# A change to a kernel

A Trainium2 kernel in raw Bass. Each change is traced through the code before it is run; then its result is given, and at the end why.

## The inputs

From the reference program:

~~~python
D_MODEL = 1024
BATCH = 1
SEQ = 256
DEPTH = 2
CTX_LEN = 256
GRID_W = 64
HEAD_DIM = 64
D_CONV = 256
CONV_W = 3
H_NA = 6
WIN_R_MAX = 8
WIN_C = 16
H_Q = 6
H_KV = 2
WINDOW = 128
BLK_Q = 128
ROPE_BASE = 10000.0
D_NA = H_NA * HEAD_DIM
D_SW = H_Q * HEAD_DIM
D_KV = H_KV * HEAD_DIM
D_MIX = D_CONV + D_NA + D_SW
N_BRANCH = 3
IN_COLS = 3 * D_CONV + 3 * D_NA + D_SW + 2 * D_KV + N_BRANCH * D_MODEL
N_GROUPS = 4
EXP_PER_GROUP = 8
N_EXPERTS = N_GROUPS * EXP_PER_GROUP
TOP_K = 2
D_EXPERT = 256
MOE_BLK = 256
EPS = 1e-6
NEG_INF = -1e30
kernel_name = "hybrid_conv_natten_swa_hmoe_dit"
_drawn_inputs = setup_inputs
def setup_inputs(seed: int = 0) -> dict:
    key = jax.random.key(seed)
    ks = jax.random.split(key, 26)
    f32 = jnp.float32
    def nrm(k, shape, scale):
        return jax.random.normal(k, shape, f32) * scale
    w_branch = jnp.concatenate([
        nrm(ks[12], (DEPTH, D_CONV, D_MODEL), D_CONV ** -0.5),
        nrm(ks[13], (DEPTH, D_NA, D_MODEL), D_NA ** -0.5),
        nrm(ks[14], (DEPTH, D_SW, D_MODEL), D_SW ** -0.5)], axis=1)
    return {
        "x": nrm(ks[0], (BATCH, SEQ, D_MODEL), 1.0),
        "c": nrm(ks[1], (BATCH, D_MODEL), 1.0),
        "ctx": nrm(ks[2], (BATCH, CTX_LEN, D_MODEL), 1.0),
        "c_ctx": nrm(ks[3], (D_MODEL,), 1.0),
        "w_mod": nrm(ks[4], (DEPTH, D_MODEL, 6 * D_MODEL), 0.5 * D_MODEL ** -0.5),
        "b_mod": nrm(ks[5], (DEPTH, 6 * D_MODEL), 0.02),
        "g_attn": 1.0 + nrm(ks[6], (DEPTH, D_MODEL), 0.05),
        "g_ffn": 1.0 + nrm(ks[7], (DEPTH, D_MODEL), 0.05),
        "w_in": nrm(ks[8], (DEPTH, D_MODEL, IN_COLS), D_MODEL ** -0.5),
        "conv_w": nrm(ks[9], (DEPTH, CONV_W, D_CONV), CONV_W ** -0.5),
        "rpb": nrm(ks[10], (DEPTH, H_NA, 2 * WIN_R_MAX - 1, 2 * WIN_C - 1), 0.1),
        "sinks": nrm(ks[11], (DEPTH, H_Q), 0.5),
        "w_branch": w_branch,
        "w_o": nrm(ks[15], (DEPTH, D_MODEL, D_MODEL), D_MODEL ** -0.5),
        "w_rg": nrm(ks[16], (DEPTH, D_MODEL, N_GROUPS), D_MODEL ** -0.5),
        "b_rg": nrm(ks[17], (DEPTH, N_GROUPS), 0.01),
        "w_re": nrm(ks[18], (DEPTH, D_MODEL, N_EXPERTS), D_MODEL ** -0.5),
        "b_re": nrm(ks[19], (DEPTH, N_EXPERTS), 0.01),
        "w_e_gate": nrm(ks[20], (DEPTH, N_EXPERTS, D_MODEL, D_EXPERT), D_MODEL ** -0.5),
        "w_e_up": nrm(ks[21], (DEPTH, N_EXPERTS, D_MODEL, D_EXPERT), D_MODEL ** -0.5),
        "w_e_down": nrm(ks[22], (DEPTH, N_EXPERTS, D_EXPERT, D_MODEL), D_EXPERT ** -0.5),
        "g_final": 1.0 + nrm(ks[23], (D_MODEL,), 0.05),
    }
def setup_inputs(seed=0):
    import zlib
    import numpy as np
    out = dict(_drawn_inputs(seed))
    spreads = {}
    factors = {'rpb': 23.741, 'sinks': 40.637, 'b_rg': 28.707, 'b_re': 7.946}
    for name, (base, spread) in spreads.items():
        noise = np.random.default_rng([zlib.crc32(name.encode()), seed]).standard_normal(out[name].shape)
        drawn = base * np.exp(spread * noise) if base else spread * noise
        out[name] = __import__('jax').numpy.asarray(drawn.astype(out[name].dtype))
    for name, factor in factors.items():
        out[name] = (out[name] * factor).astype(out[name].dtype)
    return out
~~~

## The kernel

This version passes the check below. Parts that the changes do not touch are left out, as marked.

~~~python
from contextlib import ExitStack
import numpy as np
import concourse.bass as bass
from concourse import mybir
P = 128
D = 1024
KD = D // P
SEQ, CTX, DEPTH = 256, 256, 2
NTOK = SEQ + CTX
GRID_W, HD, D_CONV, CONV_W = 64, 64, 256, 3
H_NA, WIN_R_MAX, WIN_C = 6, 8, 16
H_Q, H_KV, WINDOW = 6, 2, 128
# ... lines 13 to 19 left out
NG, EPG = 4, 8
NE = NG * EPG
NR = NG + NE
DE = 256
EPS = 1e-6
NEG = -1e30
# ... lines 26 to 29 left out
CW = 256
# ... lines 31 to 40 left out
CAP = 64
# ... lines 42 to 91 left out
MOD_ROUTE = [[(0, 5), (1, 1), (1, 0)], [(1, 5)]]
# ... lines 93 to 125 left out
STREAM = weight_stream()
# ... lines 127 to 180 left out
STEPS = [steps(l) for l in range(DEPTH)]
STEP0 = [0, len(STEPS[0])]
QT = [4, 2]
QN = [q * P for q in QT]
# ... lines 185 to 187 left out
def width(l, s):
    family, _, on_ctx = STEPS[l][s]
# ... lines 190 to 193 left out
def program(nc, t, out):
    ctx = ExitStack()
    with ctx:
# ... lines 197 to 202 left out
        def sem(name):
            return ctx.enter_context(nc.semaphore(name))
# ... lines 205 to 207 left out
        at, C = 0, {}
# ... lines 209 to 211 left out
        ident = C["ident"]
        ring = sb("ring", [P, SLOTS, KD * CW])
        X = sb("X", [P, 4, D])
# ... lines 215 to 219 left out
        arena_r, arena = rounded("arena", [P, 20, 512])
# ... lines 221 to 223 left out
        att_r, att = rounded("att", [P, 3 * 2 * 516 + 2048])
# ... lines 225 to 227 left out
        w_router = sb("w_router", [P, KD, NR])
        g_rows = sb("g_rows", [P, DEPTH, CW])
        f_mul = sb("f_mul", [P, KD, 2])
        f_add = sb("f_add", [P, KD, 2])
# ... lines 232 to 235 left out
        stat = sb("stat", [P, 24])
# ... lines 237 to 247 left out
        wts_got = sb("wts_got", [P, 2, 4])
# ... lines 249 to 251 left out
        def tile(n, k=1):
            return arena[:, n:n + k, :].rearrange("p a b -> p (a b)")
# ... lines 254 to 265 stand in the diff
        h_full = [arena[:, 8 + k, :] for k in range(KD)]
        xeT = [tile(4 * b, 4).rearrange("p (k s) -> p k s", k=KD) for b in range(2)]
        th_hi, th_lo = (h[:, :, :].rearrange("p k n -> p (k n)").rearrange("p (t d) -> p t d", t=4) for h in (h_hi, h_lo))
        sel = [att_r[:, 1320 + 1024 * b:2344 + 1024 * b].rearrange("p (t s) -> p t s", t=4) for b in range(2)]
        sel_one = att[:, 3368:4392].rearrange("p (t s) -> p t s", t=4)
        sel_spill = arena_r[:, 8, 0:4 * CAP].rearrange("p (t s) -> p t s", t=4)
        sel_spill_one = arena[:, 9, 0:4 * CAP].rearrange("p (t s) -> p t s", t=4)
# ... lines 273 to 287 left out
        S = [att[:, 1032 * b:1032 * b + 1032].rearrange("p (t c) -> p t c", t=2) for b in range(3)]
# ... lines 289 to 292 left out
        got = [[h[:, 2 * tt:2 * tt + 2, :].rearrange("p a b -> p (a b)") for h in (h_hi_f, h_lo_f)] for tt in range(4)]
# ... lines 294 to 296 left out
        pick = att[:, 0:256].rearrange("p (c t e) -> p c t e", c=2, t=4)
        prod = att[:, 256:512].rearrange("p (c t e) -> p c t e", c=2, t=4)
        both = att[:, 512:640].rearrange("p (t e) -> p t e", t=4)
        rank = att[:, 640:768].rearrange("p (t e) -> p t e", t=4)
        lem = att[:, 768:896].rearrange("p (t e) -> p t e", t=4)
# ... lines 302 to 308 stand in the diff
        consts_in = sem("consts_in")
        cond_in = sem("cond_in")
        x_in = [sem(f"x_in{tt}") for tt in range(4)]
# ... lines 312 to 321 stand in the diff
        f_rstd_ready = sem("f_rstd_ready")
        f_x_dve = sem("f_x_dve")
# ... lines 324 to 326 left out
        h_rows = sem("h_rows")
# ... lines 328 to 337 left out
        sq_done = sem("sq_done")
        ms_ready = sem("ms_ready")
        std_ready = sem("std_ready")
# ... lines 341 to 344 left out
        rstd_ready = sem("rstd_ready")
        xn_dve = sem("xn_dve")
# ... lines 347 to 353 stand in the diff
        unit_done = sem("unit_done")
        h_hi_ready = sem("h_hi_ready")
# ... lines 356 to 376 left out
        branch_done = sem("branch_done")
# ... lines 378 to 382 left out
        wo_done = sem("wo_done")
        upd_ready = sem("upd_ready")
        x_attn = sem("x_attn")
        x_moe = sem("x_moe")
        m_hi_ready = sem("m_hi_ready")
# ... lines 388 to 393 stand in the diff
        pick_ready = sem("pick_ready")
        rank_done = sem("rank_done")
        slots_ready = sem("slots_ready")
        meta_ready = sem("meta_ready")
        wts_ready = sem("wts_ready")
        yd_zero = sem("yd_zero")
        th_hi_ready = sem("th_hi_ready")
        th_lo_ready = sem("th_lo_ready")
# ... lines 402 to 420 left out
        got_in = [[sem(f"got_in{c}_{tt}") for tt in range(4)] for c in range(2)]
# ... lines 422 to 430 left out
        fin_ready = sem("fin_ready")
        stored = sem("stored")
# ... lines 433 to 439 left out
        def landed(eng, key, i=None):
# ... lines 441 to 444 left out
        MS0 = [0, 4, 5, 9, 10]
        HT_OF = [[(True, True)] * KD, [(k // 2 % 2 == 0, k // 2 % 2 == 1) for k in range(KD)]]
        def hT_count(l, k):
# ... lines 448 to 453 stand in the diff
        def mod_chunks(l, s):
# ... lines 455 to 477 left out
        X_BANK, H_BANK, G_BANK, U_BANK, Y_BANK = 0, 2, 3, 7, 4
        def stores(n, b):
            return 16 * ((n - b + 1) // 2 - (b if n > NPAIR else 0))
        SUM_BANKS = [slice(0, 3, 2), slice(4, 7, 2), slice(1, 4, 2), slice(5, 8, 2)]
# ... lines 482 to 496 left out
        def load_rev(eng, l, heads=range(H_NA)):
            for r in range(2):
                for h in heads:
                    off = ((l * H_NA + h) * RPB_R + 5 - r) * RPB_C - 48
                    src = bass.AP(t["rpb"].tensor, off, [[1, GRID_W], [RPB_C, 6], [1, GRID_W]])
                    dst = rev[r * GRID_W:(r + 1) * GRID_W, h * 384:(h + 1) * 384]
# ... lines 503 to 508 left out
        def _(sp):
# ... lines 510 to 517 left out
            def load(j, i=None, e=None):
                kind, l, c = STREAM[j]
                dst = chunk(STREAM[j])
# ... lines 521 to 645 left out
        def _(pool):
            seq = [0]
            def link(ins):
                seq[0] += 1
                ins.then_inc(pool_seq, 1)
                pool.wait_ge(pool_seq, seq[0])
# ... lines 652 to 662 left out
            def rows_out(l, sec):
                pool.wait_ge(mod_out, MOD_AT[(l, sec)] + 1)
                for s in range(2 - l):
                    pool.dma_start(mod_rows[l, sec, s].rearrange("(j n) -> j n", j=4), modr[s:P:32, l, sec, :])\
                        .then_inc(row_out[(l, sec)], 16)
            def rows_in(l, sec, dst, landing):
                pool.wait_ge(row_out[(l, sec)], 16 * (2 - l))
                for s in range(2 - l):
                    pool.dma_start(dst[s], mod_rows[l, sec, s].partition_broadcast(P)).then_inc(landing, 16)
# ... lines 672 to 690 left out
            def merge(l):
# ... lines 692 to 697 left out
                for pair in range(4):
# ... lines 699 to 703 left out
                    for half in range(2):
# ... lines 705 to 707 left out
                        pool.tensor_tensor(m, m, sig[4 + half][:, 0:n], ALU.add).then_inc(m_ready, 1)
# ... lines 709 to 727 left out
            def combine(l):
                for b in range(2):
                    pool.wait_ge(y_stored[b], stores(E0[l] + NPAIR - 1, b))
                pool.wait_ge(rows_done, l + 1)
                pool.wait_ge(slots_ready, l + 1)
                for tt in range(QT[l]):
                    for c in (0, 1) if l else (1, 0):
                        pool.indirect_dma_start(
                            out=got[tt][c], out_offset=None, in_=yd,
                            in_offset=bass.IndirectOffsetOnAxis(ap=slots_u[:, c, tt:tt + 1], axis=0))\
                            .then_inc(got_in[c][tt], 16)
# ... lines 739 to 744 left out
            for l in range(DEPTH):
                conv(l)
                rows_out(l, 2)
# ... lines 748 to 761 stand in the diff
                    rows_in(1, 5, gate_bc, gate_f_in[1])
                else:
# ... lines 764 to 766 left out
                combine(l)
# ... lines 768 to 770 left out
        def _(pe):
            mm, turn = nc.tensor.matmul, nc.tensor.transpose
# ... lines 773 to 785 left out
            def turn_h(l):
                pe.wait_ge(f_col_ready, 2 * (l + 1))
                for tt in range(QT[l]):
# ... lines 789 to 791 left out
                    for k in range(KD):
                        at = (k % 2) * SEQ + b * P
# ... lines 794 to 805 left out
            def columns(l, sec):
                bank, at = COL_BANK[(l, sec)]
# ... lines 808 to 813 left out
            def turn_xn(l, tt, ks):
# ... lines 815 to 819 left out
                for k in ks:
                    at = (k % 2) * SEQ + b * P
# ... lines 822 to 848 left out
            def project(l):
                def bank(o):
# ... lines 851 to 917 left out
            def attend(l, s):
# ... lines 919 to 924 left out
                for q in range(n):
                    for e in range(2):
                        family, h, _ = STEPS[l][s + e]
# ... lines 928 to 950 left out
            def merge(l):
# ... lines 952 to 954 left out
                def bank(pair, r):
# ... lines 956 to 963 left out
                for pair in range(4):
# ... lines 965 to 967 left out
                    for k in range(KD):
# ... lines 969 to 975 left out
                        for half in range(2):
# ... lines 977 to 980 left out
                            if k == BRANCH[b][-1]:
                                ins.then_inc(branch_done, 1)
                        if k != BRANCH[b][-1]:
                            ins.then_inc(unit_done, 1)
            def out_proj(l):
                for c in range(4):
# ... lines 987 to 992 left out
                    split_units(("wo", l, c), outs, val_sides, wo_done, (m_lo_ready, 8 * l) if c == 0 else None)
            def route(l):
                n = QN[l]
                for k in range(KD):
# ... lines 997 to 1018 stand in the diff
            def pick_x(l, picked, k, out):
                for tt in range(QT[l]):
                    for h in (th_hi, th_lo):
                        ins = mm(out, h[:, tt, k * P:(k + 1) * P], picked[:, tt, :],
                                 start=tt == 0 and h is th_hi, stop=tt == QT[l] - 1 and h is th_lo)
# ... lines 1024 to 1063 left out
                ins.then_inc(xe_turned, 1)
            def first_x(l):
                n = Q0[l]
                nt = QT[l]
                pe.wait_ge(sel_ready, n + 1)
                picked = sel[n % 2]
                for k in range(KD):
                    for key in MOD_ROUTE[l][1:]:
                        if k == ROUTE_BANK[key]:
                            pe.wait_ge(mod_out, MOD_AT[key] + 1)
                    for tt in range(nt):
                        if k == 0:
                            pe.wait_ge(th_hi_ready, QT0[l] + tt + 1)
                        mm(banks[:, k, 0:SEQ], th_hi[:, tt, k * P:(k + 1) * P], picked[:, tt, :], start=tt == 0, stop=False)
                for tt in range(nt):
                    pe.wait_ge(th_lo_ready, QT0[l] + tt + 1)
# ... lines 1080 to 1127 left out
            def own_sums(l):
                n = E0[l] + NPAIR - 1
                pe.wait_ge(own_t_ready, l + 1)
                for tt in range(QT[l]):
                    at = SUM_BANKS[tt]
# ... lines 1133 to 1184 left out
            def spill(l):
                pe.wait_ge(meta_ready, l + 1)
                n_spill = pe.value_load(meta[0:1, 0:1], min_val=0, max_val=SPILL[l])
                with pe.If(n_spill > 0):
                    pe.wait_ge(y_out, E0[l] + CHECKED)
                    pe.wait_ge(hid_ready, E0[l] + CHECKED + 1)
                    with pe.Fori(0, SPILL[l]) as b:
                        with pe.If(b < n_spill):
                            step = spill_step[l]
                            pe.wait_ge(step, b * 12 + 3)
                            for k in range(KD):
                                at = k % 4 * P
# ... lines 1197 to 1206 left out
                            down(spill_h, [[spill_d[:, 0:D], spill_d[:, D:2 * D]]]).then_inc(step, 1)
                    pe.wait_ge(step, n_spill * 12 + 2)
                    hold()
            for l in range(DEPTH):
# ... lines 1211 to 1234 left out
                for j2 in range(4):
                    mod(*MOD_ROUTE[l][0], j2)
                pe.wait_ge(upd_ready, 4 * (QT0[l] + QT[l]))
                ffn_columns(l)
# ... lines 1239 to 1248 stand in the diff
                experts(l)
        @block.scalar
        def _(act):
            seq = [0]
            fn = nc.scalar.activation
            def load_g():
                act.dma_start(g_bc, t["g_final"].partition_broadcast(P)).then_inc(g_in, 16)
# ... lines 1256 to 1260 left out
            fn(cond_s[:, :, :], cond[:, :, :], ACT.Silu).then_inc(cond_act, 1)
            def root_table():
                fn(stat[:, 16:17], ident[:, 0:1], ACT.Sqrt)
            def ffn_squares(l, c):
                for tt in range(QT[l]):
                    act.wait_ge(x_attn, 4 * QT0[l] + c * QT[l] + tt + 1)
                    at = slice(c * CW, (c + 1) * CW)
                    fn(htok[:, tt, at], X[:, tt, at], ACT.Square, accum_out=sq[:, 4 * tt + c:4 * tt + c + 1]).then_inc(f_sq_done, 1)
            def ffn_norm(l):
                m = 2 * l + 1
                act.wait_ge(ms_ready, MS0[m] + 1)
                fn(stat[:, 8:12], stat[:, 4:8], ACT.Sqrt).then_inc(std_ready, 1)
# ... lines 1273 to 1281 left out
                act.wait_ge(f_col_ready, 2 * (l + 1))
                for k in range(KD):
                    if HT_OF[l][k][0]:
                        act.wait_ge(h_turned, 2 * N0[m] + k // 2 + 1)
                        fn(hT[k][:, 0:SEQ], banks[:, k // 2 * 2, k % 2 * SEQ:(k % 2 + 1) * SEQ], ACT.Identity,
                           bias=f_add[:, k, 0:1], scale=f_mul[:, k, 0:1]).then_inc(hT_act, 1)
# ... lines 1288 to 1299 left out
            def begin(l):
                key = ("in", l, 0)
# ... lines 1302 to 1328 left out
            def project(l):
                begin(l)
                for ch in IN_ORDER:
                    if ch:
                        split_ahead(split_w, ("in", l, ch), ("in", l, IN_NEXT[ch]) if ch in IN_NEXT else None)
                    for o, (what, c, arg) in enumerate(OUTS[l]):
                        if by_act(o) and c == ch:
                            act.wait_ge(proj_done, l * N_OUT + o + 1)
                            dst, n = out_place(l, what, c, arg)
                            fn(dst, banks[:, o % 8, 0:n], ACT.Copy).then_inc(out_act, 1)
            def attention(l):
# ... lines 1340 to 1342 left out
                for s in range(n + 3):
# ... lines 1344 to 1369 left out
                    if s % 2 == 0 and 0 <= s - 4 < n:
# ... lines 1371 to 1374 left out
                        fn(arena[:, tn, q0:q0 + 2 * P], banks[:, O_BANK, 0:2 * P], ACT.Copy).then_inc(o_ready, 1)
            def gates(l):
                n = QN[l]
                fn(stat[:, 17:18], ident[:, 0:1], ACT.Sigmoid)
                for pair in range(4):
                    for r in range(6):
# ... lines 1381 to 1386 left out
                        fn(sig[r][:, 0:n], banks[:, (12 * pair + r) % 8, 0:n], ACT.Sigmoid).then_inc(sig_ready, 1)
                    if pair < 3:
                        split_ahead(split_w, ("branch", l, pair), AFTER[("branch", l, pair)])
                def merged_hi(q):
                    act.wait_ge(m_ready, 8 * l + q + 1)
                    fn(h_hi[:, q, 0:n], mT[:, q, 0:n], ACT.Copy).then_inc(m_hi_ready, 1)
# ... lines 1393 to 1407 left out
            def route(l):
                nt = QT[l]
                if l:
                    act.wait_ge(wo_done, 4 * (QT0[l] + nt))
                    for tt in range(nt):
                        act.wait_ge(f_x_act, QT0[l] + tt + 1)
# ... lines 1414 to 1432 stand in the diff
                    act.wait_ge(hid_ready, lin(i, n - 1, PPI))
                act.wait_ge(e_gate_done, lin(i, n + 1, PPI))
                fn(act_g[n % 2], banks[:, G_BANK, 0:DE], ACT.Silu).then_inc(silu_ready, 1)
            def take_y(l, p, i=None):
# ... lines 1437 to 1441 left out
                fn(y_sb[b], banks[:, Y_BANK:Y_BANK + 2, :].rearrange("p a b -> p (a b)"), ACT.Copy).then_inc(y_out, 1)
            def take_last(l):
# ... lines 1444 to 1447 left out
                fn(y_sb[b][:, 0:512], banks[:, Y_BANK, :], ACT.Copy).then_inc(y_half_out, 1)
                act.wait_ge(down_done, n + 1)
                fn(y_sb[b][:, 512:D], banks[:, Y_BANK + 1, :], ACT.Copy).then_inc(y_out, 1)
            def take_own(l):
                act.wait_ge(own_turned, l + 1)
                fn(own_t[:, 0:QN[l]], banks[:, X_BANK, 0:QN[l]], ACT.Copy).then_inc(own_t_ready, 1)
# ... lines 1454 to 1479 left out
            def spill(l):
# ... lines 1481 to 1483 left out
                with act.If(n_spill > 0):
# ... lines 1485 to 1488 left out
                    with act.Fori(0, SPILL[l]) as b:
                        with act.If(b < n_spill):
                            row = act.snap(b * CAP + LAST0)
                            act.wait_ge(step, b * 12 + 7)
                            fn(act_g[1][0:CAP, :], banks[0:CAP, G_BANK, 0:DE], ACT.Silu).then_inc(step, 1)
# ... lines 1494 to 1503 left out
            def weigh(l, tt):
                act.wait_ge(got_in[1][tt], 16)
                if tt == 0:
                    act.wait_ge(wts_ready, l + 1)
                fn(got[tt][1], got[tt][1], ACT.Copy, scale=wts_got[:, 1, tt:tt + 1]).then_inc(y_weighted, 1)
# ... lines 1509 to 1530 left out
                        scale_x(1, tt)
# ... lines 1532 to 1543 stand in the diff
            seq = [0]
            def link(ins):
                seq[0] += 1
                ins.then_inc(dve_seq, 1)
                dve.wait_ge(dve_seq, seq[0])
# ... lines 1549 to 1552 left out
            def mod_add(l, sec):
                n = MOD_AT[(l, sec)]
                if n == 0:
                    dve.wait_ge(bias_in, 16 * 2 * DEPTH)
                dve.wait_ge(mod_done, 4 * n + 4)
                dst = modr[:, l, sec, :]
                ins = v.tensor_tensor(dst, banks[:, mod_bank(l, sec), 0:CW], dst, ALU.add)
                if sec == 4:
                    link(ins)
# ... lines 1562 to 1572 stand in the diff
                    .then_inc(ms_ready, 1)
            def scale_x(l, tt):
                dve.wait_ge(std_ready, MS0[2 * l] + tt + 1)
                r = stat[:, 12 + tt:13 + tt]
                v.reciprocal(r, stat[:, 8 + tt:9 + tt]).then_inc(rstd_ready, 1)
                dve.wait_ge(rstd_ready, 4 * l + tt + 1)
                v.tensor_scalar(xn[tt][:, 0:512], X[:, tt, 0:512], r, None, ALU.mult).then_inc(xn_dve, 1)
            def columns(l, sec):
                bank, at = COL_BANK[(l, sec)]
# ... lines 1582 to 1592 left out
            def begin(l):
                key = ("in", l, 0)
# ... lines 1595 to 1607 left out
                for k in range(1, KD):
                    if k >= AHEAD:
                        split_w(key, k)
                    full(k)
                    rest_h(k - 1)
                rest_h(KD - 1)
# ... lines 1614 to 1629 stand in the diff
                                              X[:, tt, 0:512].rearrange("p (s k) -> p k s", k=KD), r, None, ALU.mult)
                    else:
                        ins = v.tensor_scalar(htok[:, tt, 0:512], X[:, tt, 0:512], r, None, ALU.mult)
                    ins.then_inc(f_x_dve, 1)
                dve.wait_ge(f_col_ready, 2 * (l + 1))
                for k in range(KD):
                    if HT_OF[l][k][1]:
                        n0 = 0 if l else SEQ
                        dve.wait_ge(h_turned, 2 * N0[m] + (0 if l else 4) + k // 2 + 1)
# ... lines 1639 to 1662 stand in the diff
                v.tensor_tensor(w_lo[:, u % AHEAD, :, :], chunk(key)[:, q * KU:(q + 1) * KU, :],
                                w_hi[:, u % AHEAD, :, :].bitcast(F32), ALU.subtract).then_inc(w_lo_ready, 1)
            def project(l):
                begin(l)
                for ch in IN_ORDER:
                    if ch:
                        split_ahead(split_w, ("in", l, ch), ("in", l, IN_NEXT[ch]) if ch in IN_NEXT else None)
                    for o, (what, c, arg) in enumerate(OUTS[l]):
                        if what in ("chan", "val") and c == ch and not by_act(o):
                            dve.wait_ge(proj_done, l * N_OUT + o + 1)
                            dst, n = out_place(l, what, c, arg)
                            v.tensor_copy(dst, banks[:, o % 8, 0:n]).then_inc(out_dve, 1)
# ... lines 1675 to 1756 left out
            def gates(l):
# ... lines 1758 to 1762 left out
                for pair in range(4):
# ... lines 1764 to 1772 left out
                    def product(r):
                        dve.wait_ge(branch_done, 24 * l + 6 * pair + r + 1)
# ... lines 1775 to 1798 left out
            def residual(l):
                dve.wait_ge(gate_a_in[l], 16 * (2 - l))
                for c in range(4):
                    split_ahead(split_w, ("wo", l, c), ("wo", l, c + 1) if c < 3 else None)
                    for tt in range(QT[l]):
                        r = c * QT[l] + tt
                        dve.wait_ge(wo_done, 4 * QT0[l] + r + 1)
                        if r >= 4:
                            dve.wait_ge(x_attn, 4 * QT0[l] + r - 3)
                        v.tensor_tensor(upd[r % 4], banks[:, r % 8, 0:CW], gate_bc[tt // 2][:, c * CW:(c + 1) * CW],
# ... lines 1809 to 1816 stand in the diff
                for tt in range(nt):
                    ins = v.max(top_g[:, tt, :], g8[:, tt, :])
                link(ins)
                for tt in range(nt):
                    v.max_index(idx_g[:, tt, :], top_g[:, tt, :], g8[:, tt, :])
                v.tensor_tensor(prod[:, 0, 0:nt, 0:8], g8[:, 0:nt, :], top_g[:, 0:nt, 0:1].to_broadcast([P, nt, 8]),
                                ALU.subtract).then_inc(router_exp_in, 1)
# ... lines 1824 to 1894 left out
            def place(l, later):
                nt = QT[l]
                ge = rt[:, 56:56 + 2 * nt].rearrange("p (c t) -> p c t", c=2)
                def picked(dst, table):
                    link(v.tensor_tensor(prod[:, 0, 0:nt, :], pick[:, 0, 0:nt, :], table, ALU.mult))
                    link(v.tensor_tensor(prod[:, 1, 0:nt, :], pick[:, 1, 0:nt, :], table, ALU.mult))
                    link(v.tensor_reduce(dst, prod[:, :, 0:nt, :], AX.X, ALU.add))
                def small(n):
                    return rt[:, n:n + 2 * nt].rearrange("p (c t) -> p c t", c=2)
                rr, s0, s1 = small(32), small(40), small(48)
                if not later:
# ... lines 1906 to 1915 stand in the diff
                    select(l, 0)
                    return
                over = prod[:, :, :, :].rearrange("p a b c -> p (a b c)")[:, 0:NE * (NBK - 1)]\
                    .rearrange("p (e m) -> p e m", e=NE)
                link(v.tensor_tensor(over, cnt[:, 0:NE].unsqueeze(2).to_broadcast([P, NE, NBK - 1]),
                                     C["thr"].unsqueeze(1).to_broadcast([P, NE, NBK - 1]), ALU.is_gt))
                nx, xin, alt = (cnt[:, q * NE:(q + 1) * NE] for q in (1, 2, 3))
                link(v.tensor_reduce(nx, over, AX.X, ALU.add))
                link(v.tensor_tensor_scan(xin, C["ones"][:, 0:NE], nx, 0.0, ALU.mult, ALU.add))
# ... lines 1925 to 1937 left out
            def row_list(l):
                for half in range(2):
                    at = slice(half * CAP, half * CAP + CAP)
                    ins = v.tensor_scalar(rows_f[at, :], cnt[at, half:NE:2], C["in_half"][at, 0:1], None, ALU.is_gt)
                link(ins)
                link(v.scalar_tensor_tensor(rows_f[:, :], rows_f[:, :], -float(NO_ROW), C["row_out"], ALU.mult, ALU.add))
# ... lines 1944 to 1959 left out
            def take_xT(l, d, q, i=None):
# ... lines 1961 to 1964 left out
                if d == 0:
                    at = [banks[:, 2 * q + kk, 0:SEQ] for kk in range(2)]
                else:
                    at = [banks[:, X_BANK + q % 2, kk * SEQ:(kk + 1) * SEQ] for kk in range(2)]
# ... lines 1969 to 2052 left out
            def spill(l):
# ... lines 2054 to 2057 left out
                with dve.If(n_spill > 0):
                    with dve.Fori(0, SPILL[l]) as b:
                        with dve.If(b < n_spill):
# ... lines 2061 to 2069 left out
                            else:
                                for k in range(KD):
                                    at = k % 4 * P
# ... lines 2073 to 2082 left out
                            if l:
                                dve.wait_ge(spill_out[1], b * 16 + 16)
# ... lines 2085 to 2100 stand in the diff
                    dve.wait_ge(y_weighted, tt + 1)
                    dve.wait_ge(got_in[0][tt], 16)
                    v.scalar_tensor_tensor(y0, y0, wts_got[:, 0, tt:tt + 1], y1, ALU.mult, ALU.add).then_inc(y_summed, 1)
                gathered(0)
                gathered(1)
                add_own(0, 0)
                gathered(2)
                add_own(0, 1)
                gathered(3)
                add_own(0, 2)
                add_own(0, 3)
            def add_own(l, tt):
                x = X[:, tt, :]
                halves = [(slice(512 * half, 512 * half + 512), banks[:, SUM_BANKS[tt], :][:, half, :]) for half in range(2)]
                dve.wait_ge(own_sum_done, QT0[l] + tt + 1)
                if l:
                    for at, total in halves:
                        ins = v.tensor_tensor(x[:, at], total, x[:, at], ALU.add)
                    ins.then_inc(x_moe, 1)
                    return
                u = got[tt][1]
                for at, total in halves:
                    ins = v.tensor_tensor(u[:, at], total, gate_bc[tt // 2][:, at], ALU.mult)
                ins.then_inc(y_gated, 1)
                if tt:
                    mean_square(1, tt - 1)
                dve.wait_ge(y_gated, tt + 1)
                v.tensor_tensor(x, x, u, ALU.add).then_inc(x_moe, 1)
                if tt:
                    scale_x(1, tt - 1)
            for l in range(DEPTH):
                if l == 0:
# ... lines 2133 to 2136 left out
                    mod_add(0, 1)
                    columns(0, 1)
                    mod_add(0, 0)
                    columns(0, 0)
                project(l)
# ... lines 2142 to 2175 stand in the diff
    import concourse.bacc as bacc
    from concourse.bass_utils import run_bass_kernel_spmd
# ... lines 2178 to 2188 left out
~~~

## The check

Each version is built for the chip and then run in the instruction-level simulator with its race detector on. The run must end, and the outputs must be finite and agree with the reference within bounds. A version can fail by a data race, a semaphore race, a deadlock, NaN or inf, wrong values, a read of memory that it has not written, or a refusal by the build. The simulator fills memory that was never written with NaN and refuses most reads of bytes that still belong to an earlier tile.

## Change 1, to the kernel above

~~~diff
--- before.py
+++ after.py
@@ -254,12 +254,10 @@
         vals = arena[:, 16:20, :]
         htok = arena[:, 12:20, :].rearrange("p (t a) b -> p t (a b)", a=2)
         mT = arena[:, 12:20, :]
-        hT = [att[:, NTOK * k:NTOK * (k + 1)] for k in range(KD)]
+        hT = [arena[:, k, :] for k in range(KD)]
         col_mul = sb("col_mul", [P, KD, 2])
         col_add = sb("col_add", [P, KD, 2])
         g_col = sb("g_col", [P, DEPTH, KD])
-        mod_scale = [tile(0, 2), tile(4, 2)]
-        mod_shift = [tile(2, 2), tile(6, 2)]
         gate_bc = [gate_t[:, s, :] for s in range(2)]
         g_bc = tile(10, 2)
         xn = [tile(2 * tt, 2) for tt in range(4)]
@@ -302,7 +300,7 @@
         cnt = att[:, 896:1024]
         lg = att[:, 1024:1024 + 4 * NR].rearrange("p (t e) -> p t e", t=4)
         g8 = att[:, 1280:1312].rearrange("p (t e) -> p t e", t=4)
-        lgT = att[0:NR, 3072:3072 + NTOK]
+        lgT = [att[p0:p0 + NR, 3072:3072 + NTOK] for p0 in (0, 64)]
         rope_t = att[:, 2304:2304 + 4 * SEQ].rearrange("p (a b) -> p a b", a=4)
         upd = [att[:, 3072:3328], att[:, 3328:3584], att[:, 3584:3840], att[:, 3840:4096]]
         banks = ctx.enter_context(nc.psum_tensor("banks", [P, 8, 512], F32))
@@ -312,10 +310,9 @@
         small_in = [sem(f"small_in{l}") for l in range(DEPTH)]
         bias_in = sem("bias_in")
         g_rows_in = sem("g_rows_in")
-        row_out = {key: sem(f"row_out{key[0]}_{key[1]}") for key in ((0, 2), (0, 4), (0, 3), (0, 5), (1, 2), (1, 5))}
+        row_out = {key: sem(f"row_out{key[0]}_{key[1]}") for key in ((0, 2), (0, 5), (1, 2), (1, 5))}
         gate_a_in = [sem(f"gate_a_in{l}") for l in range(DEPTH)]
         gate_f_in = [sem(f"gate_f_in{l}") for l in range(DEPTH)]
-        ffn_rows_in = sem("ffn_rows_in")
         f_cols_done = sem("f_cols_done")
         f_col_ready = sem("f_col_ready")
         f_sq_done = sem("f_sq_done")
@@ -347,7 +344,6 @@
         xn_act = sem("xn_act")
         h_full_act = sem("h_full_act")
         h_full_dve = sem("h_full_dve")
-        h_scaled = sem("h_scaled")
         h_turned = sem("h_turned")
         w_hi_ready = sem("w_hi_ready")
         w_lo_ready = sem("w_lo_ready")
@@ -388,6 +384,7 @@
         m_lo_ready = sem("m_lo_ready")
         lgT_done = sem("lgT_done")
         lgT_out = sem("lgT_out")
+        lgT_out_dve = sem("lgT_out_dve")
         lg_done = sem("lg_done")
         router_exp_in = sem("router_exp_in")
         router_exp = sem("router_exp")
@@ -448,6 +445,7 @@
             return tuple(sum(x[e] for x in HT_OF[l][:k + 1]) + (KD if l else 0) for e in range(2))
         COL_BANK = {(0, 1): (7, 0), (0, 0): (7, 0), (1, 1): (6, 0), (1, 0): (6, 2 * KD)}
         MOD_BANK, O_BANK = 7, 6
+        ROW_BANKS = [(4, 5), (3, 0), (4, 5), (3, 0)]
         ROUTE_BANK = {(0, 5): 0, (1, 1): 7, (1, 0): 6, (1, 5): 0}
         def mod_bank(l, sec):
             return ROUTE_BANK.get((l, sec), MOD_BANK)
@@ -748,14 +746,7 @@
                 if l:
                     pool.wait_ge(y_gated, QT0[1])
                 rows_in(l, 2, gate_bc, gate_a_in[l])
-                if l == 0:
-                    rows_out(0, 4)
-                    rows_out(0, 3)
                 merge(l)
-                if l == 0:
-                    pool.wait_ge(branch_done, 24)
-                    rows_in(0, 4, mod_scale, ffn_rows_in)
-                    rows_in(0, 3, mod_shift, ffn_rows_in)
                 residual(l)
                 rows_out(l, 5)
                 if l:
@@ -997,22 +988,33 @@
                     act_n, dve_n = hT_count(l, max(k, 1))
                     pe.wait_ge(hT_act, act_n)
                     pe.wait_ge(hT_dve, dve_n)
-                    ins = mm(banks[0:NR, 0, 0:n], w_router[:, k, :], hT[k][:, 0:n], start=k == 0, stop=k == KD - 1)
+                    p0 = k % 2 * 64
+                    ins = mm(banks[p0:p0 + NR, 0, 0:n], w_router[:, k, :], hT[k][:, 0:n], start=k < 2, stop=k >= KD - 2)
                 ins.then_inc(lgT_done, 1)
                 pe.wait_ge(lgT_out, l + 1)
-                hold()
+                pe.wait_ge(lgT_out_dve, l + 1)
                 for tt in range(QT[l]):
-                    ins = turn(banks[:, 2, tt * NR:(tt + 1) * NR], lgT[:, tt * P:(tt + 1) * P], ident[0:NR, 0:NR])
+                    for half, p0 in enumerate((0, 64)):
+                        ins = mm(banks[:, 2, tt * NR:(tt + 1) * NR], lgT[half][:, tt * P:(tt + 1) * P],
+                                 ident[p0:p0 + NR, p0:p0 + NR], start=half == 0, stop=half == 1)
                 ins.then_inc(lg_done, 1)
+            def turn_rows(tiles):
+                for tt in tiles:
+                    if tt >= 2:
+                        pe.wait_ge(th_hi_ready, tt - 1)
+                    for k in range(KD):
+                        ins = turn(banks[:, ROW_BANKS[tt][k // 4], k % 4 * P:(k % 4 + 1) * P], hT[k][:, tt * P:(tt + 1) * P], ident)
+                    ins.then_inc(h_rows, 1)
             def ranks(l):
                 pe.wait_ge(pick_ready, l + 1)
                 nt = QT[l]
                 pairs = both[:, 0:nt, :].rearrange("p t e -> p (t e)")
                 mm(banks[:, 1, 0:nt * NE], C["upper"], pairs, start=True, stop=nt == 1)
                 for u in range(1, nt):
-                    mm(banks[:, 1, u * NE:nt * NE], C["ones"], pairs[:, 0:(nt - u) * NE], start=False, stop=u == nt - 1)
+                    ins = mm(banks[:, 1, u * NE:nt * NE], C["ones"], pairs[:, 0:(nt - u) * NE], start=False, stop=u == nt - 1)
+                ins.then_inc(rank_done, 1)
                 for u in range(nt):
-                    ins = mm(banks[:, 1, 4 * NE:5 * NE], C["ones"], both[:, u, :], start=u == 0, stop=u == nt - 1)
+                    ins = mm(banks[:, 2, 8 * NE:9 * NE], C["ones"], both[:, u, :], start=u == 0, stop=u == nt - 1)
                 ins.then_inc(rank_done, 1)
             def hold():
                 pe.nop().then_inc(pe_held, 1)
@@ -1239,10 +1241,14 @@
                 pe.wait_ge(mod_out, MOD_AT[MOD_ROUTE[l][0]] + 1)
                 turn_h(l)
                 route(l)
+                if l == 0:
+                    turn_rows((0, 1))
                 for k, sec in MOD_ROUTE[l][1:2]:
                     for j2 in range(4):
                         mod(k, sec, j2)
                 ranks(l)
+                if l == 0:
+                    turn_rows((2, 3))
                 for k, sec in MOD_ROUTE[l][2:]:
                     for j2 in range(4):
                         mod(k, sec, j2)
@@ -1414,19 +1420,20 @@
                         act.wait_ge(f_x_dve, QT0[l] + tt + 1)
                         fn(th_hi[:, tt, :], htok[:, tt, :], ACT.Copy).then_inc(th_hi_ready, 1)
                 act.wait_ge(lgT_done, l + 1)
-                fn(lgT[:, 0:QN[l]], banks[0:NR, 0, 0:QN[l]], ACT.Copy).then_inc(lgT_out, 1)
+                fn(lgT[0][:, 0:QN[l]], banks[0:NR, 0, 0:QN[l]], ACT.Copy).then_inc(lgT_out, 1)
                 for r, (dst, src) in enumerate((
                     (prod[:, 0, 0:nt, 0:8], prod[:, 0, 0:nt, 0:8]),
                     (rt[:, 16:16 + nt], rt[:, 12:12 + nt]),
                 )):
                     act.wait_ge(router_exp_in, 2 * l + r + 1)
                     fn(dst, src, ACT.Exp).then_inc(router_exp, 1)
-                if l == 0:
-                    act.wait_ge(wo_done, 4 * nt)
-                    for tt in range(nt):
-                        act.wait_ge(h_rows, tt + 1)
-                        fn(th_hi[:, tt, :].rearrange("p (k s) -> p k s", k=KD),
-                           htok[:, tt, :].rearrange("p (s k) -> p k s", k=KD), ACT.Copy).then_inc(th_hi_ready, 1)
+                    if l == 0:
+                        for tt in (2 * r, 2 * r + 1):
+                            act.wait_ge(h_rows, tt + 1)
+                            for dst in (htok[:, tt, :], th_hi[:, tt, :]):
+                                for half, b in enumerate(ROW_BANKS[tt]):
+                                    ins = fn(dst[:, half * 512:half * 512 + 512], banks[:, b, :], ACT.Copy)
+                            ins.then_inc(th_hi_ready, 1)
             def silu(l, p, i=None):
                 n = E0[l] + p
                 if n >= 2:
@@ -1532,12 +1539,15 @@
             for tt in range(2):
                 act.wait_ge(x_moe, QT0[1] + tt + 1)
                 fn(htok[:, tt, :], X[:, tt, :], ACT.Square, accum_out=stat[:, tt:tt + 1]).then_inc(sq_done, 1)
-            act.wait_ge(ms_ready, MS0[4] + 1)
-            fn(stat[:, 8:12], stat[:, 4:8], ACT.Sqrt).then_inc(std_ready, 1)
-            for tt in range(2):
-                act.wait_ge(fin_ready, tt + 1)
-                act.dma_start(out[0, tt * P:(tt + 1) * P, :], htok[:, tt, :]).then_inc(stored, 16)
-            act.wait_ge(stored, 32)
+                act.wait_ge(ms_ready, MS0[4] + tt + 1)
+                fn(stat[:, 8 + tt:9 + tt], stat[:, 4 + tt:5 + tt], ACT.Sqrt).then_inc(std_ready, 1)
+            act.wait_ge(fin_ready, 1)
+            act.dma_start(out[0, 0:P, :], htok[:, 0, :]).then_inc(stored, 16)
+            for half in range(2):
+                at = slice(512 * half, 512 * half + 512)
+                act.wait_ge(fin_ready, 2 + half)
+                act.dma_start(out[0, P:2 * P, at], htok[:, 1, at]).then_inc(stored, 16)
+            act.wait_ge(stored, 48)
         @block.vector
         def _(dve):
             v = nc.vector
@@ -1562,11 +1572,6 @@
                     dve.wait_ge(g_rows_in, 16 * 2 * DEPTH)
                     ins = v.scalar_tensor_tensor(dst, dst, 1.0, g_rows[:, l, :], ALU.add, ALU.mult)
                 ins.then_inc(mod_out, 1)
-            def rstd(m, tiles):
-                dve.wait_ge(sq_done, 8 + len(tiles))
-                v.tensor_scalar(stat[:, 4:8], stat[:, 0:4], 1.0 / D, EPS, ALU.mult, ALU.add).then_inc(ms_ready, 1)
-                dve.wait_ge(std_ready, MS0[m] + 1)
-                link(v.reciprocal(stat[:, 12:16], stat[:, 8:12]))
             def mean_square(l, tt):
                 dve.wait_ge(sq_done, 4 * l + tt + 1)
                 v.tensor_scalar(stat[:, 4 + tt:5 + tt], stat[:, tt:tt + 1], 1.0 / D, EPS, ALU.mult, ALU.add)\
@@ -1614,16 +1619,19 @@
                 split_ahead(split_w, None, ("in", l, IN_NEXT[0]))
             def ffn_norm(l):
                 m, nt = 2 * l + 1, QT[l]
-                for n, (dst, bank) in enumerate(((f_mul, 6), (f_add, 7))):
-                    dve.wait_ge(f_cols_done, 2 * l + n + 1)
-                    v.tensor_copy(dst[:, :, :], banks[:, bank, 0:2 * KD].rearrange("p (k s) -> p k s", s=2)).then_inc(f_col_ready, 1)
                 dve.wait_ge(f_sq_done, 4 * (QT0[l] + nt))
                 link(v.tensor_reduce(stat[:, 0:nt], sq[:, 0:4 * nt].rearrange("p (t c) -> p t c", c=4), AX.X, ALU.add))
                 v.tensor_scalar(stat[:, 4:8], stat[:, 0:4], 1.0 / D, EPS, ALU.mult, ALU.add).then_inc(ms_ready, 1)
                 dve.wait_ge(std_ready, MS0[m] + 1)
                 v.reciprocal(stat[:, 12:16], stat[:, 8:12]).then_inc(f_rstd_ready, 1)
+                mod_add(*MOD_ROUTE[l][0])
                 dve.wait_ge(f_rstd_ready, l + 1)
                 for tt in range(nt):
+                    if tt == nt // 2:
+                        for n, (dst, bank) in enumerate(((f_mul, 6), (f_add, 7))):
+                            dve.wait_ge(f_cols_done, 2 * l + n + 1)
+                            v.tensor_copy(dst[:, :, :], banks[:, bank, 0:2 * KD].rearrange("p (k s) -> p k s", s=2))\
+                                .then_inc(f_col_ready, 1)
                     r = stat[:, 12 + tt:13 + tt]
                     if l:
                         ins = v.tensor_scalar(htok[:, tt, :].rearrange("p (k s) -> p k s", k=KD)[:, :, 0:64],
@@ -1639,24 +1647,10 @@
                         v.tensor_scalar(hT[k][:, n0:n0 + SEQ], banks[:, k // 2 * 2 + (0 if l else 1), k % 2 * SEQ:(k % 2 + 1) * SEQ],
                                         f_mul[:, k, n0 // SEQ:n0 // SEQ + 1], f_add[:, k, n0 // SEQ:n0 // SEQ + 1],
                                         ALU.mult, ALU.add).then_inc(hT_dve, 1)
-                if l == 0:
-                    dve.wait_ge(ffn_rows_in, 64)
-                    for tt in range(nt):
-                        v.scalar_tensor_tensor(htok[:, tt, :], X[:, tt, :], stat[:, 12 + tt:13 + tt], mod_scale[tt // 2],
-                                               ALU.mult, ALU.mult).then_inc(h_scaled, 1)
-            def shift_rows():
-                for tt in range(4):
-                    dve.wait_ge(h_scaled, tt + 1)
-                    v.tensor_tensor(htok[:, tt, :], htok[:, tt, :], mod_shift[tt // 2], ALU.add).then_inc(h_rows, 1)
-            def rest_rows(l):
-                for tt in range(QT[l]):
+            def rest_rows(l, tiles):
+                for tt in tiles:
                     dve.wait_ge(th_hi_ready, QT0[l] + tt + 1)
-                    h = htok[:, tt, :]
-                    hi, lo = th_hi[:, tt, :], th_lo[:, tt, :]
-                    if l == 0:
-                        h = h.rearrange("p (s k) -> p k s", k=KD)
-                        hi, lo = (x.rearrange("p (k s) -> p k s", k=KD) for x in (hi, lo))
-                    v.tensor_tensor(lo, h, hi.bitcast(F32), ALU.subtract).then_inc(th_lo_ready, 1)
+                    v.tensor_tensor(th_lo[:, tt, :], htok[:, tt, :], th_hi[:, tt, :].bitcast(F32), ALU.subtract).then_inc(th_lo_ready, 1)
             def split_w(key, q):
                 u = UNIT0[key] + q
                 dve.wait_ge(w_hi_ready, u + 1)
@@ -1809,8 +1803,10 @@
                                         ALU.mult).then_inc(upd_ready, 1)
             def route(l):
                 nt = QT[l]
+                dve.wait_ge(lgT_done, l + 1)
+                v.tensor_copy(lgT[1][:, 0:QN[l]], banks[64:64 + NR, 0, 0:QN[l]]).then_inc(lgT_out_dve, 1)
+                link(v.memset(g8[:, :, :], NEG))
                 dve.wait_ge(lg_done, l + 1)
-                link(v.memset(g8[:, :, :], NEG))
                 link(v.tensor_tensor(lg[:, 0:nt, :], banks[:, 2, 0:nt * NR].rearrange("p (t n) -> p t n", t=nt),
                                      b_router[:, :].unsqueeze(1).to_broadcast([P, nt, NR]), ALU.add))
                 link(v.tensor_copy(g8[:, 0:nt, 0:NG], lg[:, 0:nt, 0:NG]))
@@ -1906,10 +1902,11 @@
                     dve.wait_ge(router_exp, 2 * l + 1)
                     link(v.tensor_reduce(rt[:, 4:4 + nt], prod[:, 0, 0:nt, 0:8], AX.X, ALU.add))
                     picked(s0, C["slot0"].unsqueeze(1).to_broadcast([P, nt, NE]))
-                    dve.wait_ge(rank_done, l + 1)
-                    v.tensor_copy(rank[:, 0:nt, :], banks[:, 1, 0:nt * NE].rearrange("p (t e) -> p t e", t=nt))
-                    link(v.tensor_copy(cnt[:, 0:NE], banks[:, 1, 4 * NE:5 * NE]))
+                    dve.wait_ge(rank_done, 2 * l + 1)
+                    link(v.tensor_copy(rank[:, 0:nt, :], banks[:, 1, 0:nt * NE].rearrange("p (t e) -> p t e", t=nt)))
                     picked(rr, rank[:, 0:nt, :])
+                    dve.wait_ge(rank_done, 2 * l + 2)
+                    v.tensor_copy(cnt[:, 0:NE], banks[:, 2, 8 * NE:9 * NE])
                     link(v.tensor_scalar(ge, rr, float(CAP), None, ALU.is_ge))
                     link(v.tensor_tensor(s0, s0, rr, ALU.add))
                     link(v.scalar_tensor_tensor(slots_f[:, :, 0:nt], ge, float(MAIN), s0, ALU.mult, ALU.add))
@@ -2085,16 +2082,18 @@
                                 dve.wait_ge(step, b * 12 + 12)
                                 v.tensor_tensor(spill_y, banks[0:CAP, Y_BANK:Y_BANK + 2, :].rearrange("p a b -> p (a b)"),
                                                 gate_bc[0][0:CAP, :], ALU.mult).then_inc(step, 1)
-            def combine(l):
-                dve.wait_ge(wts_ready, l + 1)
-                if l:
-                    for tt in range(QT[1]):
-                        x = X[:, tt, :]
-                        dve.wait_ge(got_in[0][tt], 32)
-                        link(v.scalar_tensor_tensor(x, got[tt][0], wts_got[:, 0, tt:tt + 1], x, ALU.mult, ALU.add))
-                        dve.wait_ge(got_in[1][tt], 32)
-                        link(v.scalar_tensor_tensor(x, got[tt][1], wts_got[:, 1, tt:tt + 1], x, ALU.mult, ALU.add))
-                    return
+            def gathered_row(tt, c):
+                x = X[:, tt, :]
+                dve.wait_ge(got_in[c][tt], 32)
+                link(v.scalar_tensor_tensor(x, got[tt][c], wts_got[:, c, tt:tt + 1], x, ALU.mult, ALU.add))
+            def final_scale(tt):
+                dve.wait_ge(std_ready, MS0[4] + tt + 1)
+                link(v.reciprocal(stat[:, 12 + tt:13 + tt], stat[:, 8 + tt:9 + tt]))
+                for at in ((slice(0, D),), (slice(0, 512), slice(512, D)))[tt]:
+                    v.scalar_tensor_tensor(htok[:, tt, at], X[:, tt, at], stat[:, 12 + tt:13 + tt], g_bc[:, at],
+                                           ALU.mult, ALU.mult).then_inc(fin_ready, 1)
+            def combine():
+                dve.wait_ge(wts_ready, 1)
                 dve.wait_ge(gate_f_in[0], 32)
                 def gathered(tt):
                     y0, y1 = got[tt]
@@ -2142,34 +2141,37 @@
                 attention(l)
                 gates(l)
                 residual(l)
-                mod_add(*MOD_ROUTE[l][0])
                 ffn_norm(l)
                 if l:
-                    rest_rows(1)
+                    rest_rows(1, range(2))
                 route(l)
                 if l == 0:
-                    shift_rows()
+                    mod_add(*MOD_ROUTE[0][1])
                 place(l, False)
-                for k, sec in MOD_ROUTE[l][1:]:
-                    mod_add(k, sec)
                 if l == 0:
-                    rest_rows(0)
+                    rest_rows(0, range(2))
+                    mod_add(*MOD_ROUTE[0][2])
+                    rest_rows(0, range(2, 4))
                 experts(l)
                 if l:
                     continue
-                combine(0)
+                combine()
                 for q in range(AHEAD):
                     split_w(("in", 1, 0), q)
                 mean_square(1, 3)
                 scale_x(1, 3)
-            combine(1)
-            for tt in range(2):
-                add_own(1, tt)
-            rstd(4, [0, 1])
+            dve.wait_ge(wts_ready, 2)
+            for c in range(2):
+                gathered_row(0, c)
+            add_own(1, 0)
+            gathered_row(1, 0)
+            mean_square(2, 0)
+            gathered_row(1, 1)
+            add_own(1, 1)
             dve.wait_ge(g_in, 16)
-            for tt in range(2):
-                v.scalar_tensor_tensor(htok[:, tt, :], X[:, tt, :], stat[:, 12 + tt:13 + tt], g_bc,
-                                       ALU.mult, ALU.mult).then_inc(fin_ready, 1)
+            final_scale(0)
+            mean_square(2, 1)
+            final_scale(1)
 INPUTS = ["x", "c", "ctx", "c_ctx", "w_mod", "b_mod", "g_attn", "g_ffn", "w_in", "conv_w", "rpb", "sinks",
           "w_branch", "w_o", "w_rg", "b_rg", "w_re", "b_re", "w_e_gate", "w_e_up", "w_e_down", "g_final"]
 def kernel(**inputs):
~~~

### Trace

1. The diff, hunk by hunk.
 - `hT` moves from `att` to `arena[:, k, :]`, tiles 0-7. `mod_scale` and `mod_shift` go.
 - `lgT` becomes two blocks, partitions 0-35 and 64-99.
 - Semaphores `ffn_rows_in`, `h_scaled`, `row_out` (0,4) and (0,3) go; `lgT_out_dve` comes.
 - `ROW_BANKS` names banks 4,5 / 3,0 / 4,5 / 3,0.
 - Pool drops the row DMAs of sections 4 and 3.
 - PE `route`: logits into two partition halves of bank 0, summed by matmul into bank 2; `hold()` goes. `turn_rows` is new. `ranks` increments twice and puts the totals in bank 2, columns 256-287.
 - ACT copies turned rows to `htok` and `th_hi`.
 - The tail on ACT and DVE runs per tile, with three stores.
 - DVE `ffn_norm`, `rest_rows`, `route`, `place`, `combine` and the main order are rearranged.

2. `hT` in arena 0-7. Its writers wait on `h_turned`, which follows the output projection on PE, so the merge work has ended. Its readers are `route` and `turn_rows`. `xeT` overlaps tiles 0-7, but its contents come from `first_x`, later on PE; the Trainium skill says matmuls complete in program order. This closes on PE order.

3. Feature order of the turned rows. The old copy took `"p (s k) -> p k s"` into `(k s)`. The new transpose of `hT[k]` lands at bank `ROW_BANKS[tt][k // 4]`, column `k % 4 * P`, so position k*128+s. Both halves are copied in that order to `htok` and `th_hi`, and `rest_rows` subtracts them plainly. The layouts agree.

4. Split logits. For k=0, `start=k < 2` opens partitions 0-35 (quadrants 0,1); k=1 opens 64-99 (quadrants 2,3). Zero regions are per bank and quadrant, so neither clears the other. k=6 and 7 close them. ACT reads quadrants 0,1 while DVE reads 2,3, which is allowed. PE waits on both `lgT_out` and `lgT_out_dve`.

5. Summing the halves. For each tt, half 0 contracts partitions 0-35 and half 1 contracts 64-99, both into `banks[:, 2, tt * NR:(tt + 1) * NR]`. The operands start at partitions 0 and 64, so these are different row tiles, back to back, on one bank and the same quadrants. The Trainium skill says software must keep different row tiles from writing one bank at the same time, and that such writes raise a collision. No wait stands between them, and the old `hold()` is gone. This is a suspected bank conflict, depending on whether the check models row tiles. The values themselves would be right: `start=half == 0`, then an add.

6. `ranks`. For nt=4, `ins` is u=3's matmul and gives increment 1; the totals give increment 2. For nt=2, u=1 exists, so `ins` is bound. DVE waits `2 * l + 1`, then `2 * l + 2`: 1,2 and 3,4. The totals go to bank 2 while DVE reads bank 1; the lg data in bank 2 was read before `pick_ready`. The unlinked `cnt` copy is followed by linked operations on the same FIFO engine before `cnt`'s printed uses. Closed.

7. `turn_rows((0, 1))`, banks 4,5,3,0. The turned h in those banks was read before `hT_act`/`hT_dve` reached the counts `route` waits for. Bank 0's logits are covered by the two lgT waits. `mod(0,5)` in bank 0 was covered by the `mod_out` wait before `turn_h`. Closed.

8. `turn_rows((2, 3))`. tt=2 waits `th_hi_ready` 1 before overwriting banks 4,5; tt=3 waits 2 before banks 3,0. ACT's increment for a tile follows all four copies. Closed.

9. Who protects tile 3's data in bank 0 from the next PE writer? ACT reads it in r=1, tt=3: `fn(dst[:, half * 512:half * 512 + 512], banks[:, b, :], ACT.Copy)` with b=0, and then raises `th_hi_ready` to 4. PE goes on to `mod` (1,0), which uses bank 6, then to experts. `first_x(0)` waits `sel_ready` n+1, then at k=0, tt=0 only `pe.wait_ge(th_hi_ready, QT0[l] + tt + 1)`, which is 1. It then issues `mm(banks[:, k, 0:SEQ], ..., start=tt == 0)` into bank 0. PE already met value 2 in step 8, so this wait adds nothing. The wait for 4 comes only at tt=3, after three matmuls on bank 0.

10. Does `sel_ready` imply `th_hi_ready` 4? DVE reaches `select(l, 0)` inside `place`, which waits `router_exp` 1 and `rank_done`. `router_exp` 1 comes before ACT touches even tile 0. `rest_rows(0, range(2, 4))`, which does wait for tiles 2 and 3, stands after `place`. The body of `select` is left out, so a hidden wait is not excluded. The `mod_out` waits in `first_x` apply at k=6 and 7 only, after bank 0. Banks 3, 4 and 5 are safe, since k=0's loop reached 4 first. Before the change ACT filled `th_hi` from SBUF, so bank 0 had no such reader; this exposure is new. In time, `mod` (1,0) probably separates the two, but no printed semaphore does. Any wait that experts places before `first_x` is in left-out lines.

11. Deadlock. ACT's h_rows 1,2 need PE after `route` only; h_rows 3,4 need `ranks`, which needs `pick_ready` from DVE `route`. DVE's `mod_add` (1,1) needs PE's `mod` before `ranks`. `f_col_ready` now comes halfway through DVE's rows; PE only needs it in `turn_h`. No cycle is found.

12. `th_hi` overwrites `h_hi` without the old `wo_done` wait; `h_rows` comes from PE after the output projection, which covers it.

13. Tail. `mean_square(2, tt)` waits `sq_done` 9 and 10; ACT waits `ms_ready` 11 and 12; DVE waits `std_ready` 11 and 12. DVE raises `x_moe` for tile 1 before `final_scale(0)`. `fin_ready` goes 1,2,3 against waits 1,2,3, and the stores sum to 48. Closed.

14. Weighing. Numbers, counts and progress hold. Two PSUM hazards remain: the unguarded write of bank 0 in `first_x` against ACT's copy of tile 3, and the unsynchronised row tiles in bank 2. The row tiles come first in the run but depend on the simulator modelling them. The bank 0 pair is unordered by every printed line. Both are bank or data races. The forecast is a data race, with doubt left for a wait in the unprinted `select` or experts lines.

Verdict before the run: it fails with a data race (chance of passing: 42 in 100).

### Result

The version failed with a data race.

~~~text
PsumBankConflict: PSUM bank conflict (core 0): PE WRITE(banks) and the earlier PE WRITE(banks) both use PSUM bank 2, partitions 0-31, and nothing orders them: the earlier instruction is PE instruction #2419 and engine PE is only synchronized with PE instructions through #2418. PSUM collision: two Tensor Engine matmuls from different row tiles (stationary operands at SBUF partitions 0 and 64, tiling mode 64x128) write the same PSUM bank quadrant (partitions 0-127 and 0-127) without ordering. The PE array runs different row tiles of one tiling mode concurrently; on trn2 this is NRT error 1004 (PSUM_COLLISION) at 4 or more fp32 columns per matmul and silently wrong sums at 1-2 columns.
Prior Instruction I-4258 :  PE Matmult wait:S[lgT_out_dve]>=1 out=[dt.float32@banks_set+1024:[[4096, 128], [1, 36]]] in=[dt.float32@consts_set:[[2072, 36], [1, 36]], dt.float32@att_set+3072:[[5144, 36], [1, 128]]] start_tensor_calc=True stop_tensor_calc=False tile_size=(64, 128) tile_position=(0, 0) 
Current Instruction I-4259 :  PE Matmult out=[dt.float32@banks_set+1024:[[4096, 128], [1, 36]]] in=[dt.float32@consts_set+132672:[[2072, 36], [1, 36]], dt.float32@att_set+332288:[[5144, 36], [1, 128]]] start_tensor_calc=False stop_tensor_calc=True tile_size=(64, 128) tile_position=(64, 0) 
~~~

## Trying a fix

Step 5 found it: PE instruction #2419 (I-4259, stationary at partition 64) writes bank 2 unordered after I-4258 (partition 0). Giving half 1 bank 1, with DVE adding both, orders them. The added `first_x` wait closes step 9's unordered bank 0 write.

~~~diff
--- before.py
+++ after.py
@@ -996,6 +996,6 @@
                 for tt in range(QT[l]):
                     for half, p0 in enumerate((0, 64)):
-                        ins = mm(banks[:, 2, tt * NR:(tt + 1) * NR], lgT[half][:, tt * P:(tt + 1) * P],
-                                 ident[p0:p0 + NR, p0:p0 + NR], start=half == 0, stop=half == 1)
+                        ins = mm(banks[:, 2 - half, tt * NR:(tt + 1) * NR], lgT[half][:, tt * P:(tt + 1) * P],
+                                 ident[p0:p0 + NR, p0:p0 + NR], start=True, stop=True)
                 ins.then_inc(lg_done, 1)
             def turn_rows(tiles):
@@ -1069,4 +1069,5 @@
                 nt = QT[l]
                 pe.wait_ge(sel_ready, n + 1)
+                pe.wait_ge(th_hi_ready, QT0[l] + nt)
                 picked = sel[n % 2]
                 for k in range(KD):
@@ -1810,4 +1811,6 @@
                 link(v.tensor_tensor(lg[:, 0:nt, :], banks[:, 2, 0:nt * NR].rearrange("p (t n) -> p t n", t=nt),
                                      b_router[:, :].unsqueeze(1).to_broadcast([P, nt, NR]), ALU.add))
+                link(v.tensor_tensor(lg[:, 0:nt, :], banks[:, 1, 0:nt * NR].rearrange("p (t n) -> p t n", t=nt),
+                                     lg[:, 0:nt, :], ALU.add))
                 link(v.tensor_copy(g8[:, 0:nt, 0:NG], lg[:, 0:nt, 0:NG]))
                 for tt in range(nt):
~~~

The two row tiles no longer share a bank. Bank 1's old data is read before `route` through `upd_ready` and the hT counts, and `ranks` rewrites it only after `pick_ready`, behind both linked adds. The wait in `first_x` asks for a count that its k=0 loop needs anyway, so it adds no cycle. Bias is now added before half 1, a rounding change. Faults in left-out `select` or experts lines may still appear. Chance of passing: 77 in 100.

The patched version passed the check.

The run confirms that the reported pair is gone; the patched version was not run on a chip. The patch cures the fault by separation, not by "orders them": half 1 now has bank 1. #2419 is the earlier I-4258, not I-4259. The sum in PSUM is given up for a second DVE add. The `first_x` wait was not tested alone; `pick_ready` "behind both linked adds" rests on left-out lines.

## Why change 1 failed

The deciding rule stands in the message and in the Trainium skill's PSUM page: queue order on PE does not keep different row tiles of one tiling mode off one bank and quadrant, and the page measured error 1004 at four or more fp32 columns; here there are 36. Before the change one `turn` per `tt` read partitions 0-35 only, so all these writes used one row tile. A chip would be harmed too, though this kernel was not run on one.

The trace in hindsight. The forecast was right. Step 5 decided it, with the reported pair and rule; the result settles its doubt whether the check models row tiles. Step 14's ranking, that they "come first in the run", also holds.

Steps 9 and 10 named a second race: `first_x` overwriting bank 0 while ACT copies tile 3. They rested partly on the left-out `select` and experts lines, and no run shows that race. The patched version adds `pe.wait_ge(th_hi_ready, QT0[l] + nt)` before bank 0 is written, so it does not have it. Step 11's freedom from deadlock is not shown by the failing run, which stopped earlier; the patched version, with the same order of work on PE and one more wait, ran to its end.

To carry over. When a change splits a contraction over two partition ranges and sums both halves into one PSUM region, check the operands' start partitions: different row tiles of one tiling mode writing one bank and quadrant need a wait or an explicit drain between them, even on the same engine, or separate banks or one row tile.
